# A change to a kernel

A Trainium2 kernel in raw Bass. Each change is traced through the code before it is run; then its result is given, and at the end why.

## The inputs

From the reference program:

~~~python
D_MODEL = 1024
BATCH = 1
SEQ = 512
DEPTH = 2
CHUNK = 64
MIX_WIDTH = D_MODEL
ATT_HEADS = 8
ATT_HEAD_DIM = 64
ATT_WIDTH = ATT_HEADS * ATT_HEAD_DIM
LEFT_CHUNKS = 8
BAND = (LEFT_CHUNKS + 1) * CHUNK
REL_CLIP = 256
RET_HEADS = 4
RET_HEAD_DIM = 128
RET_WIDTH = RET_HEADS * RET_HEAD_DIM
SPLIT_WIDTHS = (ATT_WIDTH, ATT_WIDTH, ATT_WIDTH, ATT_WIDTH,
                RET_WIDTH, RET_WIDTH, RET_WIDTH, RET_WIDTH)
IN_WIDTH = sum(SPLIT_WIDTHS)
EPS = 1e-6
ROPE_BASE = 10000.0
NEG_INF = -1e30
DEPTH_2 = 1
D_MIX = D_MODEL
N_MIXERS = 4
GROUP_W = D_MIX // N_MIXERS
HEAD_DIM = 64
N_HEADS_GROUP = GROUP_W // HEAD_DIM
QK_SCALE = HEAD_DIM ** -0.5
POOL_WINDOWS = (2, 4, 8, 16)
POOL_CH = GROUP_W // len(POOL_WINDOWS)
MAX_WINDOW = 16
RWKV_DECAY_LORA = 64
RWKV_A_LORA = 64
RWKV_GATE_LORA = 128
RWKV_COLS = 3 * GROUP_W + RWKV_DECAY_LORA + RWKV_A_LORA + RWKV_GATE_LORA
RWKV_GN_EPS = 64e-5
GLA_GATE_LORA = 16
GLA_GATE_TAU = 16.0
GLA_COLS = 4 * GROUP_W + GLA_GATE_LORA
def setup_inputs(seed=0):
    out = dict(first_inputs(seed))
    for name, value in second_inputs(seed + 1).items():
        if name != "x":
            out[name + "_2"] = value
    return out
def setup_inputs(seed=0):
    import zlib
    import numpy as np
    out = dict(_drawn_inputs(seed))
    spreads = {}
    factors = {'rel_bias': 6.771,
     'pool_b_2': 8.0,
     'rwkv_w2_2': 2.879,
     'rwkv_k_k_2': 15.825,
     'rwkv_ln_w_2': 2.683,
     'rwkv_ln_b_2': 29.314}
    for name, (base, spread) in spreads.items():
        noise = np.random.default_rng([zlib.crc32(name.encode()), seed]).standard_normal(out[name].shape)
        drawn = base * np.exp(spread * noise) if base else spread * noise
        out[name] = __import__('jax').numpy.asarray(drawn.astype(out[name].dtype))
    for name, factor in factors.items():
        out[name] = (out[name] * factor).astype(out[name].dtype)
    return out
~~~

## The kernel

This version passes the check below. Parts that the changes do not touch are left out, as marked.

~~~python
import itertools
import math
from contextlib import ExitStack
import concourse.bass as bass
import numpy as np
from concourse import mybir
F32 = mybir.dt.float32
F32R = mybir.dt.float32r
I32 = mybir.dt.int32
ALU = mybir.AluOpType
ACT = mybir.ActivationFunctionType
AX_X = mybir.AxisListType.X
P = 128
# ... lines 14 to 32 left out
ORDER = (32, 16, 8, 4, 2, 1, 64, 128, 256)
# ... lines 34 to 59 left out
MIXER = {"same_head": (0, 128), "before": (128, 64), "upto": (192, 64), "pairs": (256, 7 * 128),
# ... lines 61 to 72 left out
    SHARED_BY.update((_name, _sem) for _name in _names.split(","))
# ... lines 74 to 76 left out
        self.sems, self.count, self.at, self.bank = {}, {}, {}, {}
# ... lines 78 to 86 left out
    def of(self, name, *key):
        if self.known is None:
            return self.sem(name), 1
        name, value = self.known[(name, *key)]
        return self.sem(name), value
# ... lines 92 to 104 left out
    def wait_ge(self, sem, value):
        if value > self.seen.get(sem.name, 0):
            self.seen[sem.name] = value
            self.e.wait_ge(sem, value)
# ... lines 109 to 133 left out
        self.nc, self.names, self.at, self.end = nc, names, -(-at // 32) * 32, end
    def room(self, name, *shape, dt=F32):
        self.names[name] = self.names.get(name, 0) + 1
        size = -(-int(np.prod(shape)) * 4 // 32) * 32
# ... lines 138 to 142 left out
class Memory:
# ... lines 144 to 171 left out
        self.banks = [ctx.enter_context(nc.psum_tensor(f"bank{i}", [P, 512], F32)) for i in range(BANKS)]
# ... lines 173 to 175 left out
        for norm, at in ((FFN_NORM[0], self.gates_at), (FFN_NORM[1], self.scores_at)):
# ... lines 177 to 214 left out
    def mixers(self, region, rotary_at, xg_at, phase_at, end):
# ... lines 216 to 238 left out
        m.near = r.room("near", 4, TT * P)
# ... lines 240 to 278 left out
        at, n = COLS[name]
# ... lines 280 to 283 left out
        at = COLS[name][0] + i
        return self.cols[rows, at:at + 1]
    def table(self, name):
        at, n = MIXER[name]
        return self.mix.mixer[:, at:at + n]
    def pairs(self, m):
        n = LEVELS.index(m)
        return self.table("pairs")[:, n * P:(n + 1) * P]
    def chunk_pairs(self, m):
        n = LEVELS.index(m) - 1
        return self.table("chunk_pairs")[:, n * CHUNK:(n + 1) * CHUNK]
    def pair_mask(self, m, n_tiles):
        v = halves(self.pairs(m), m, True)
# ... lines 297 to 313 left out
def halves(ap, m, right, dims="p (n c) -> p n c"):
    v = ap.rearrange(dims, c=2 * m) if "t" not in dims else ap.rearrange(dims, t=TT, c=2 * m)
    at = slice(m, 2 * m) if right else slice(0, m)
    return v[:, :, at] if len(v.shape) == 3 else v[:, :, :, at]
# ... lines 318 to 338 left out
def tensor_engine(e, s, mem, units):
    p, of, bank = Engine(e, s), s.of, s.bank
    banks, x = mem.banks, mem.x
    emptied, held, turn, used = [None] * BANKS, set(), [0], [0]
    def take(key, freed_by):
        i = turn[0] % BANKS
        while i in held:
            turn[0] += 1
            i = turn[0] % BANKS
        turn[0] += 1
        if emptied[i]:
            p.wait_ge(*of(*emptied[i]))
        bank[key], emptied[i] = i, freed_by
        return i
    def again(old, key, freed_by):
        i = bank[old]
        p.wait_ge(*of(*emptied[i]))
        bank[key], emptied[i] = i, freed_by
        held.discard(i)
        return i
    def group(out, pairs, *signal):
        for n, (lhsT, rhs) in enumerate(pairs):
            made = e.matmul(out, lhsT, rhs, start=n == 0, stop=n == len(pairs) - 1)
# ... lines 362 to 377 left out
    def feature_major(key, freed_by, n_units, k_tiles, rhs, made):
        i, k = take(key, freed_by), 0
# ... lines 380 to 391 left out
    def feature_pair(outs, k_tiles, rhs, made):
        two = [(key, take(key, freed_by), next_unit()) for key, freed_by in outs]
        for k in range(k_tiles):
            p.wait_ge(*of(*made(k)))
            for key, i, (n, high, low) in two:
# ... lines 397 to 400 left out
    def feature_steps(key, freed_by, k_tiles, rhs, made):
        i = take(key, freed_by)
# ... lines 403 to 459 left out
        for k, (made, squares) in enumerate(sums):
# ... lines 461 to 491 left out
    def layer(n):
        m = mem.layers[n]
        p.mark("TensorE at", "layer", n)
        def projected(name, f, *freed_by):
            feature_major((name, n, f), freed_by, 1, KT, xg, xg_low(n))
# ... lines 497 to 538 left out
        def filler():
            for name, f in [("qk", f) for f in QK_ORDER[2:]] + [("ag", f) for f in range(4)]:
                freed_by = "qk landed" if name == "qk" else "ag scaled"
                yield from feature_steps((name, n, f), (freed_by, n, f), KT, xg, xg_low(n))
# ... lines 543 to 597 left out
        for _ in filling:
            pass
        out = {}
        for step, (g, half, pair) in enumerate(OUT_STEPS):
            two = (4 * g + 2 * pair, 4 * g + 2 * pair + 1)
            if step == 3:
                held.difference_update(last_banks)
            if half:
                out.update((f, take(("out", n, f), ("out added", n, f))) for f in two)
                held.update(out[f] for f in two)
            i_unit, high, low = next_unit()
            for f in two:
                for key in range(4):
                    c = blk((f % 2) * 4 + key)
                    p.wait_ge(*(of("ret low", n, TT - 1) if half else of("att low", n, key)))
                    last = three_passes(banks[out[f]][:, :], (high[:, c], low[:, c]), m.y(4 * half + key),
                                        half == 1 and key == 0, half == 0 and key == 3)
                if f % 2:
                    last.then_inc(*p.up("weights used", i_unit))
                    if not half:
                        p.mark("out", n, f)
                elif not half:
                    last.then_inc(*p.up("out", n, f))
            if not half:
                held.difference_update(out[f] for f in two)
    def feed_forward(w):
        m, n = mem.ffn[w], FFN_NORM[w]
        p.mark("TensorE at", "ffn", w)
        order = [(what, f) for f in range(FT) for what in ("gate", "up")]
        def project(what, f):
            feature_major((what, w, f), (what + " scaled", w, f), 1, KT, xg, xg_low(n))
        first = 0 if n == MID_NORM else 2
        if first:
            feature_pair([((what, w, f), (what + " scaled", w, f)) for what, f in order[:2]], KT, xg, xg_low(n))
        for what, f in order[first:AHEAD]:
            project(what, f)
        (mid_sums() if n == MID_NORM else rms_sums(n))
        project(*order[AHEAD])
        (mid_spread() if n == MID_NORM else rms_spread(n))
        for what, f in order[AHEAD + 1:]:
            project(what, f)
        p.mark("xg read", n)
        output_product(n, 3, FT, lambda k: (m.h_high[:, k, :], m.h_low[:, k, :]),
                       lambda k: ("h low", w, k))
    def keep_busy(n):
        i = take(("unread", turn[0]), None)
        for _ in range(n):
            e.matmul(banks[i][:, :], mem.ones, mem.inv_rms, start=True, stop=True)
    def warm():
        i = take(("unread", turn[0]), None)
        p.wait_ge(*of("unread ones"))
        for _ in range(6):
            e.matmul(banks[i][:, :], mem.ones, mem.cos, start=True, stop=True)
    def mixers():
        m, n = mem.mix, MIX_NORM
        p.mark("TensorE at", "mixers")
        def projected(name, f, *freed_by):
            feature_major((name, f), freed_by, 1, KT, xg, xg_low(n))
        projected("pool in", 0, "pool in landed", 0)
        projected("pool in", 1, "pool in landed", 1)
        rms_norm(n)
        def pool_outputs():
            for f in range(2):
                for r in (slice(0, 64), slice(64, 128)):
                    i = take(("pool out", f, r.start), ("y pool", f, r.start))
                    p.wait_ge(*of("pooled"))
                    group(banks[i][r, :], [(m.pool_w[r, f, :], m.window[r, f, :])], "pool out", f, r.start)
        def linear_attention(name, fill):
            q2, k2, c2, v2 = m.operands[name]
            fill(0)
            p.wait_ge(*of("decay summed", name, 1))
            for two in HEAD_PAIRS:
                out = [take(("near", name, h), ("near", name, h)) for h in two]
                for t in range(TT):
                    for h, i in zip(two, out):
                        r, g = head_tile(h)
                        made = e.matmul(banks[i][:, blk(t)], k2[r, g, blk(t)], q2[r, g, blk(t)], start=True, stop=True)
                        if t == TT - 1:
                            made.then_inc(*p.up("near product", name, h))
            def scores(n):
# ... lines 678 to 690 stand in the diff
                    for two in HEAD_PAIRS:
                        out = [take(("pairs", name, n, h), ("far", name, n, h)) for h in two]
                        for k in range(2):
                            for h, i in zip(two, out):
                                r, g = head_tile(h)
                                if size == 128:
                                    made = e.matmul(banks[i][:, blk(k)], x2[r, g, blk(2 * k)], x2[r, g, blk(2 * k + 1)],
                                                    start=True, stop=True)
                                else:
                                    made = e.matmul(banks[i][:, k * 256:(k + 1) * 256], x2[r, g, blk(k)],
                                                    x2[r, g, 256:512], start=True, stop=True)
                                if k:
                                    made.then_inc(*p.up("pairs", name, n, h))
                p.mark("factors read", name, n)
            for n in range(len(ORDER)):
                if n + 1 < len(ORDER):
                    fill(n + 1)
                if name == "gla" and n == len(ORDER) - 1:
                    fill(len(ORDER))
                    keep_busy(2)
                scores(n)
            if name == "hgrn":
                fill(len(ORDER))
            last = len(ORDER) - 1
# ... lines 715 to 720 stand in the diff
                    for h in HEADS:
                        v_cols = slice(h * 64, (h + 1) * 64)
                        products = [(m.near[:, near_slot(h), blk(t)], v2[:, t, v_cols])]
                        if t % 2:
                            products.append((m.far[:, h, blk(t // 2)], v2[:, t - 1, v_cols]))
                        if t >= 2:
                            for key in range(2):
                                at = 256 + key * 256 + (t - 2) * P
                                products.append((m.far[:, h, at:at + P], v2[:, key, v_cols]))
                        at = (t % 2) * G + h * 64
                        group(banks[i][:, at:at + 64], products, "mixed", name, half)
        for f in range(2):
            projected("hgrn q", f, "hgrn q landed", f)
            projected("hgrn k", f, "hgrn k landed", f)
        p.wait_ge(s.loads("mixer tables"), 16 * 6)
        def gla_steps():
            i = take(("gla a",), ("gla a landed",))
            p.wait_ge(*of("gla weights"))
            for k in range(KT):
                r = slice(k % 4 * 32, k % 4 * 32 + 32)
                made = e.matmul(banks[i][r, :], m.gla_w[:, k, :], x[:, k, :], start=k < 4, stop=k >= 4)
            made.then_inc(*p.up("gla a"))
            for f in range(2):
                projected("gla q", f, "gla q landed", f)
                yield
                if f == 0:
                    for part in range(2):
                        i = take(("gla gate", part), ("gla sized", part))
                        p.wait_ge(*of("gla a landed"))
                        group(banks[i][:, :], [(m.gla_w2[:, blk(part)], m.ga)], "gla gate", part)
                projected("gla k", f, "gla k landed", f)
                yield
        values_h, others, values_g = token_major("v", "hgrn", 1, n), gla_steps(), token_major("v", "gla", 1, n)
        def fill_hgrn(n):
            if n == 0:
                next(values_h)
                next(values_h)
                pool_outputs()
            else:
                next(values_h if n < 3 else others if n < 7 else values_g)
        linear_attention("hgrn", fill_hgrn)
        def rwkv_steps():
            for f in range(8):
                projected("rwkv", f, "rwkv landed", f)
                yield
        def operand_steps():
            for f in range(2):
                for what, r in (("sigma", slice(0, 64)), ("a gate", slice(64, 128))):
                    i = take((what, f), (what, f))
                    p.wait_ge(*of("rwkv tanh"))
                    group(banks[i][:, :], [(m.lora[r, 0, blk(f)], m.mixed[r, 6, :])], what + " in", f)
            i = take(("key norm",), ("key floored",))
            p.wait_ge(*of("key squares"))
            for t in range(TT):
                for f in range(2):
                    at = 4 * t + 2 * f
                    group(banks[i][:, at:at + 2], [(m.key_sq[:, f, blk(t)], mem.table("same_head")[:, 0:P:64])], "key norm")
            yield
            yield
            for f in range(2):
                i = take(("key turned", f), ("key scaled", f))
                p.wait_ge(*of("key spread"))
                transposes(i, [flat(m.key_sq)[:, blk(2 * t + f)] for t in range(TT)], "key turned", f)
            yield
            for half in range(2):
                i = take(("gate out", half), ("g tok", half))
                p.wait_ge(*of("rwkv sigmoid"))
                for j in range(2):
                    group(banks[i][:, j * G:(j + 1) * G], [(m.mixed[:, 7, blk(2 * half + j)], m.lora[:, 1, :])],
                          "gate out", half)
            yield
        projections, operand_prep = rwkv_steps(), operand_steps()
        def fill_gla(n):
            if n < 2:
                if n == 0:
                    next(values_g)
                next(projections)
            elif n < 6:
                next(projections)
                if n in (2, 4):
# ... lines 801 to 812 left out
    def inverse(m):
        operand_of = {"AT": "kkE", "X": "kkE", "A_ak": "kI", "M_rk": "rE", "M_rb": "rE"}
        def gram(what, two, left, right):
            out = [take((what, h), {"AT": ("XT made", 2, h), "X": ("X made", 2, h)}.get(what, (what, h))) for h in two]
            p.wait_ge(*of(operand_of[what]))
            for t in range(TT):
                for c in (0, 1):
                    for h, i in zip(two, out):
# ... lines 821 to 826 left out
        def per_chunk(key, freed_by, left, right, out):
            i = take(key, freed_by)
# ... lines 829 to 848 left out
        for two in HEAD_PAIRS:
            gram("AT", two, m.bI, m.kkE)
            if not two[0]:
                bonus_sums(0)
                bonus_sums(1)
            gram("X", two, m.kkE, m.bI)
            if not two[0]:
                bonus_sums(2)
                bonus_sums(3)
            for t in two:
                turn_operands(t)
        held.discard(bonus)
        def side_products():
            for two in HEAD_PAIRS:
                gram("A_ak", two, m.kI, m.kkE)
                yield
                for h in two:
# ... lines 866 to 871 left out
                gram("M_rk", two, m.kI, m.rE)
                yield
                gram("M_rb", two, m.bI, m.rE)
                yield
        side = side_products()
        for size in (2, 4, 8, 16, 32):
            half_of = lambda ap, right, size=size: lambda t, c: halves(ap[rows_of(c), in_chunk(t)], size, right)
# ... lines 879 to 904 left out
        for two in HEAD_PAIRS:
            for h in two:
# ... lines 907 to 909 left out
            f = two[0] // 2
            out = [take(("W2T product", f, c), ("W2T", 2 * f + c)) for c in (0, 1)]
            for t in range(TT):
                for h in two:
# ... lines 914 to 1017 left out
def vector_engine(e, s, mem, units):
    v, of, x = Engine(e, s), s.of, mem.x
    done, used = [0], [0]
    def bank(*key):
        return mem.banks[s.bank[key]]
# ... lines 1023 to 1289 left out
        use()
    def feed_forward(w):
        m, n = mem.ffn[w], FFN_NORM[w]
        fence("ffn", w)
        use()
        if n == MID_NORM:
            for f in range(1, KT):
                weigh_square(f)
                if f in (3, 5):
                    use()
            use()
            mid_norm()
        else:
            use(AHEAD - 1)
            rms_norm(n)
        use()
        for f in range(FT):
            b = f % 2
            use(units_at(f))
            if n == MID_NORM and 1 <= f <= KT:
                layers_normed(f - 1)
            v.wait_ge(*of("gate", w, f))
            v.wait_ge(*of("rms ready", n))
            tt(m.gate[:, b, :], bank("gate", w, f)[:, :], mem.inv_rms, ALU.mult, "gate scaled", w, f)
            v.wait_ge(*of("up", w, f))
            tt(m.up[:, b, :], bank("up", w, f)[:, :], mem.inv_rms, ALU.mult, "up scaled", w, f)
            if f == 0:
                use()
            v.wait_ge(*of("silu", w, f))
            tt(m.up[:, b, :], m.gate[:, b, :], m.up[:, b, :], ALU.mult, "gated", w, f)
            v.wait_ge(*of("h high", w, f))
            tt(m.h_low[:, f, :], m.up[:, b, :], m.h_high[:, f, :].bitcast(F32), ALU.subtract, "h low", w, f)
        output_product(n, 3, 0.5)
    def mixers():
        m, n, small = mem.mix, MIX_NORM, mem.small
        fence("mixers")
        use(2)
        rms_norm(n)
        memset(m.p_in[:, :, 0:m.pad], 0.0, *STEP)
        tt(small[:, 168:170], mem.columns("pool_b"), mem.columns("pool_scale"), ALU.mult, "pool shift")
        v.wait_ge(*of("rms ready", n))
        for f in range(2):
            v.wait_ge(*of("pool in", f))
            tt(m.p_in[:, f, m.pad:], bank("pool in", f)[:, :], mem.inv_rms, ALU.mult, "pool in landed", f)
        def linear_attention(name, fill, mix):
            q2, k2, c2, v2 = m.operands[name]
            y = m.y_tok[name]
            for f in range(2):
                scan(c2[:, f, :], c2[:, f, :], "decay summed", name, f)
            def sides(n):
                return [halves(flat(ap), ORDER[n], side) for ap in (c2, m.E2[n % 2]) for side in (False, True)]
            def logs(n):
                size = ORDER[n]
                cl, cr, el, er = sides(n)
                nb = SEQ // size
                if size > 64:
                    right = halves(flat(c2), size // 2, True)
                    last = halves(flat(c2), size // 2, False)[:, :, size // 2 - 1:size // 2]
                    v.wait_ge(*of("exp factor", name, n - 1))
                    tt(right, right, last.to_broadcast([P, 2 * nb, size // 2]), ALU.add, *STEP)
                border = cl[:, :, size - 1:size].to_broadcast([P, nb, size])
                if n >= 2:
                    v.wait_ge(*of("factors read", name, n - 2))
                elif name == "gla":
                    v.wait_ge(*of("factors read", "hgrn", len(ORDER) - 1 - n))
                if size < 64:
                    tt(el, border, cl, ALU.subtract, *STEP)
                    tt(er, cr, border, ALU.subtract, "log factor", name, n)
                else:
                    tt(el, border, cl, ALU.subtract, "log factor", name, n)
            def factors(n):
                exps, k_and_q = by_halves(flat(m.E2[n % 2]), flat(k2), flat(q2), ORDER[n])
                v.wait_ge(*of("exp factor", name, n))
                tt(exps, exps, k_and_q, ALU.mult, "factors", name, n)
            logs(0)
            fill(0)
            factors(0)
            for h in HEADS:
                v.wait_ge(*of("near product", name, h))
                tt(tiles(m.near[:, near_slot(h), :]), tiles(bank("near", name, h)[:, :]), over_tiles(mem.ident), ALU.mult,
# ... lines 1370 to 1376 stand in the diff
                    near = flat(m.near[:, 2 * k:2 * k + 2, :]).rearrange("p (t n c) -> p t n c", t=2 * TT, c=2 * size)
                    v.wait_ge(*of("pairs", name, n, k))
                    v.wait_ge(*v.before())
                    e.copy_predicated(near[:, :, :, size:], mem.pair_mask(size, 2 * TT).bitcast(I32),
                                      data).then_inc(*v.up("pairs taken", name, n, k))
            for n in range(len(ORDER)):
                mix(n)
                if n + 1 < len(ORDER):
# ... lines 1385 to 1391 stand in the diff
                    fill(n + 1)
            fill(len(ORDER))
            mix(len(ORDER))
            def finish():
                squares = groups_of(flat(k2 if name == "hgrn" else mem.square), G)
                v.wait_ge(*of("mixed landed", name, 1))
                tt(squares, y, y, ALU.mult, *STEP)
                width = G if name == "hgrn" else 64
                n_norms = TT * G // width
                ms = small[:, 128:128 + n_norms]
                split = lambda ap: ap.rearrange("p t (h d) -> p (t h) d", d=width)
                reduce(ms, split(squares), "mean square", name)
                yield
                v.wait_ge(*of("root", name))
                recip(ms, ms, *STEP)
                tt(split(y), split(y), ms.unsqueeze(2).to_broadcast([P, n_norms, width]), ALU.mult, *STEP)
                v.wait_ge(*of("gate bent", name))
                tt(y, y, v2[:, :, G:], ALU.mult, "y made", name)
                yield
            return finish
        def value_steps(name):
            for u in range(KT // 2):
                use()
                yield
        lb, e_lb, keep_lb = small[:, 160:162], small[:, 162:164], small[:, 164:166]
        logits = mem.cols[:, COLS["lb_logits"][0]:COLS["lb_logits"][0] + 2]
        tt(e_lb, logits, logits, ALU.subtract, "lb centred")
        v.wait_ge(*of("lb raised"))
        recip(lb, e_lb, *STEP)
        tt(e_lb, e_lb, lb, ALU.mult, *STEP)
        tt(lb, e_lb, e_lb, ALU.subtract, *STEP)
        ts(keep_lb, lb, -1.0, 1.0, ALU.mult, ALU.add, *STEP)
        q2, k2, c2, _ = m.operands["hgrn"]
        low = m.E2[0]
        for f in range(2):
            use()
            v.wait_ge(*of("hgrn q", f))
            tt(q2[:, f, :], bank("hgrn q", f)[:, :], mem.inv_rms, ALU.mult, "hgrn q landed", f)
            use()
            v.wait_ge(*of("hgrn k", f))
            tt(k2[:, f, :], bank("hgrn k", f)[:, :], mem.inv_rms, ALU.mult, "hgrn k landed", f)
            v.wait_ge(*of("hgrn silu", f))
            v.wait_ge(*of("hgrn sigmoid", f))
            ts(c2[:, f, :], c2[:, f, :], keep_lb[:, f:f + 1], lb[:, f:f + 1], ALU.mult, ALU.add, *STEP)
            ts(k2[:, f, :], c2[:, f, :], -1.0, 1.0, ALU.mult, ALU.add, *STEP)
            ts(low[:, f, :], c2[:, f, :], 2.0 ** -60, None, ALU.max, ALU.bypass, *STEP)
            ts(c2[:, f, :], c2[:, f, :], 1e-30, 2.0 ** -60, ALU.max, ALU.min, "forget", f)
        v.wait_ge(s.loads("mixer tables"), 16 * 6)
        v.wait_ge(*of("hgrn logs"))
        tt(c2, c2, low, ALU.add, *STEP)
        def gla_steps():
            q2, k2, c2, v2 = m.operands["gla"]
            v.wait_ge(*of("gla a"))
            tt(m.ga, bank("gla a")[:, :], mem.inv_rms, ALU.mult, "gla a landed")
            for f in range(2):
                use()
                v.wait_ge(*of("gla q", f))
                stt(q2[:, f, :], bank("gla q", f)[:, :], 0.125, mem.inv_rms, ALU.mult, ALU.mult, "gla q landed", f)
                yield
                if f == 0:
                    for part in range(2):
                        v.wait_ge(*of("gla gate", part))
                        ts(c2[:, part, :], bank("gla gate", part)[:, :], mem.col("gla_b", part), 0.0, ALU.add, ALU.min,
                           "gla low", part)
                use()
                v.wait_ge(*of("gla k", f))
                tt(k2[:, f, :], bank("gla k", f)[:, :], mem.inv_rms, ALU.mult, "gla k landed", f)
                if f:
                    v.wait_ge(*of("gla logs"))
                    tt(flat(c2), flat(c2), flat(v2[:, 0:2, :]), ALU.subtract, *STEP)
                yield
        values_h, others, values_g = value_steps("hgrn"), gla_steps(), value_steps("gla")
        def fill_hgrn(n):
            if n == 0:
                next(values_h)
                next(values_h)
            else:
                next(values_h if n < 3 else others if n < 7 else values_g)
        finish_hgrn = linear_attention("hgrn", fill_hgrn, lambda n: None)
        mu = mem.cols[:, COLS["rwkv_mu"][0]:COLS["rwkv_mu"][0] + 8]
# ... lines 1472 to 1536 left out
    def inverse(m, finish_gla):
# ... lines 1538 to 1555 left out
        def side_products():
            for two in HEAD_PAIRS:
                for h in two:
# ... lines 1559 to 1564 left out
                for h in two:
                    masked("M_rk", m.M_rk[:, h, :], h, mem.table("upto"))
                yield
                for h in two:
# ... lines 1569 to 1571 left out
        for size in (2, 4, 8, 16, 32):
            def update(what, ap, right, h):
                part = halves(ap, size, right)
# ... lines 1575 to 1689 left out
def scalar_engine(e, s, mem, units, t):
    a, of, x = Engine(e, s), s.of, mem.x
    done, used = [0], [0]
    def bank(*key):
        return mem.banks[s.bank[key]]
    def act(out, in_, *signal, func=ACT.Identity, scale=1.0, bias=0.0, accum=None):
        if a.last:
            a.wait_ge(*a.before())
        e.activation(out, in_, func, bias=bias, scale=scale, accum_out=accum).then_inc(*a.up(*signal))
# ... lines 1699 to 1730 left out
        before = TIME_BEFORE.get(norm)
# ... lines 1732 to 1862 left out
            if j:
                a.wait_ge(*of("att out", n, j - 1))
            act(heads(m.inverse), small[:, at:at + 8].unsqueeze(2).to_broadcast([P, 8, 64]), "inverses spread", n, j)
        def inverse_rows(j):
            a.wait_ge(*of("inverses", n, j))
            act(m.inverse, bank("inverses", n, j)[:, :], "inverse rows", n, j)
        negate_strips(0, 1, 2, 3)
        filling = filler()
        for step in range(len(ATT_STEPS) + 2):
            if step < len(ATT_STEPS):
                scores(*ATT_STEPS[step])
                for _ in range(FILL_STEPS[step]):
                    next(filling, None)
            if step == 6:
                negate_strips(4, 5)
            if step == 10:
                negate_strips(6, 7)
            if step >= TT and step % TT == 0:
                spread_inverses(step // TT - 1)
            if 1 <= step <= len(ATT_STEPS):
                turn_probs(*ATT_STEPS[step - 1])
            if step < TT:
                turn_output(step)
            if TT < step < len(ATT_STEPS) and step % TT == 1:
                inverse_rows(step // TT - 1)
        for _ in filling:
            pass
        use()
        for j in range(4):
            a.wait_ge(*of("ag scaled", n, j))
            act(m.feat["ag"][:, j, :], m.feat["ag"][:, j, :], "ag bent", n, j, func=ACT.Silu)
        inverse_rows(3)
        for j in range(4):
            a.wait_ge(*of("att gated", n, j))
            act(m.att_high[:, j, :], m.raw_y[:, j, :], "att high", n, j)
        last = len(OUT_STEPS) - 1
        for step, (g, half, pair) in enumerate(OUT_STEPS):
            if 0 < step < last:
                use()
            if not half:
                for f in (4 * g + 2 * pair, 4 * g + 2 * pair + 1):
                    xg_high(NEXT_NORM[n], f)
                    if f == KT - 1:
                        use()
                    square(NEXT_NORM[n], f)
    def feed_forward(w):
        m, n = mem.ffn[w], FFN_NORM[w]
        fence("ffn", w)
        use(AHEAD)
        (mid_root() if n == MID_NORM else rms_root(n))
        use()
        rms_ready(n)
        if n == MID_NORM:
            mid_ready()
        use()
        for f in range(FT):
            b = f % 2
            use(units_at(f))
            a.wait_ge(*of("gate scaled", w, f))
            act(m.gate[:, b, :], m.gate[:, b, :], "silu", w, f, func=ACT.Silu)
            a.wait_ge(*of("gated", w, f))
            act(m.h_high[:, f, :], m.up[:, b, :], "h high", w, f)
        output_product(n, 3)
    def mixers():
        m, n, small = mem.mix, MIX_NORM, mem.small
        fence("mixers")
        use(2)
        rms_norm(n)
        def linear_attention(name, fill):
            q2, k2, c2, v2 = m.operands[name]
            def factor(n):
                size, x2 = ORDER[n], m.E2[n % 2]
                cr = halves(flat(c2), size, True)
                el, er = (halves(flat(x2), size, side) for side in (False, True))
                scale = 1.0 if name == "hgrn" else 1.0 / 16
                a.wait_ge(*of("log factor", name, n))
                if size < 64:
                    act(flat(x2), flat(x2), "exp factor", name, n, func=ACT.Exp, scale=scale)
                else:
                    act(er, cr, *STEP, func=ACT.Exp, scale=scale)
# ... lines 1943 to 1948 stand in the diff
                for h in HEADS:
                    a.wait_ge(*of("pairs", name, n, h))
                    act(m.far[:, h, at], bank("pairs", name, n, h)[:, 0:at.stop - at.start], "far", name, n, h)
            if name == "hgrn":
                fill(0)
                factor(0)
            else:
                factor(0)
                fill(0)
            for n in range(len(ORDER)):
                if n + 1 < len(ORDER):
                    factor(n + 1)
                    fill(n + 1)
                elif name == "gla":
                    fill(n + 1)
                scores(n)
            if name == "hgrn":
                fill(len(ORDER))
            for half in range(2):
                a.wait_ge(*of("mixed", name, half))
                if name == "gla" and half:
                    preset("XT", m.XT)
                act(m.y_tok[name][:, 2 * half:2 * half + 2, :], groups_of(bank("mixed", name, half)[:, :], G),
                    "mixed landed", name, half, scale=0.125 if name == "hgrn" else 1.0)
                if name == "gla" and not half:
                    a.wait_ge(*of("factors read", "gla", len(ORDER) - 1))
                    preset("X", m.X)
            def finish():
                width = G if name == "hgrn" else 64
                ms = small[:, 128:128 + TT * G // width]
                a.wait_ge(*of("mean square", name))
                act(ms, ms, "root", name, func=ACT.Sqrt, scale=1.0 / width, bias=EPS)
            return finish
        def bend_gate(name):
            gate = m.operands[name][3][:, :, G:]
            a.wait_ge(*of(landed("v", TT - 1), name, TT - 1))
            act(gate, gate, "gate bent", name, func=ACT.Sigmoid if name == "hgrn" else ACT.Silu)
        def value_steps(name):
            for u in range(KT // 2):
                use()
                if u == KT // 2 - 1:
                    a.wait_ge(*of("v", name))
                    for i in range(TT):
                        act(m.operands[name][3][:, i, :], bank("v", name, i)[:, :], "v landed by S", name, i,
                            scale=mem.inv_rms_t[:, i:i + 1])
                yield
        e_lb = small[:, 162:164]
        a.wait_ge(*of("lb centred"))
        act(e_lb, e_lb, "lb raised", func=ACT.Exp)
        q2, k2, c2, _ = m.operands["hgrn"]
        low = m.E2[0]
        for f in range(2):
            use()
            a.wait_ge(*of("hgrn q landed", f))
            act(q2[:, f, :], q2[:, f, :], "hgrn silu", f, func=ACT.Silu)
            use()
            a.wait_ge(*of("hgrn k landed", f))
            act(c2[:, f, :], k2[:, f, :], "hgrn sigmoid", f, func=ACT.Sigmoid)
        a.wait_ge(s.loads("mixer tables"), 16 * 6)
        a.wait_ge(*of("forget", 1))
        act(flat(low), flat(low), *STEP, func=ACT.Ln)
        act(flat(c2), flat(c2), "hgrn logs", func=ACT.Ln, scale=2.0 ** 60)
        def gla_steps():
            v2 = m.operands["gla"][3]
            use()
            yield
            use()
            for f in range(2):
                a.wait_ge(*of("gla low", f))
                act(v2[:, f, :], bank("gla gate", f)[:, :], "gla sized", f, func=ACT.Abs, bias=mem.col("gla_b", f))
            sizes = flat(v2[:, 0:2, :])
            act(sizes, sizes, *STEP, func=ACT.Exp, scale=-1.0)
            yield
            use()
            act(sizes, sizes, "gla logs", func=ACT.Ln, bias=1.0)
            yield
            use()
            bend_gate("hgrn")
            yield
        values_h, others, values_g = value_steps("hgrn"), gla_steps(), value_steps("gla")
# ... lines 2029 to 2104 left out
    def inverse(m, finish_gla):
# ... lines 2106 to 2112 left out
        def side_products():
            for two in HEAD_PAIRS:
                yield
                for h in two:
# ... lines 2117 to 2123 left out
        for size in (2, 4, 8, 16, 32):
# ... lines 2125 to 2215 left out
    g, of = Engine(e, s), s.of
# ... lines 2217 to 2312 left out
        for size in (2, 4, 8, 16, 32):
# ... lines 2314 to 2332 left out
    q, of, x = Engine(e, s), s.of, mem.x
# ... lines 2334 to 2363 left out
def constants():
# ... lines 2365 to 2377 left out
        at, n = MIXER[name]
# ... lines 2379 to 2384 left out
    put("pairs", np.stack([pair(m, r, c) for m in LEVELS], 1).astype(f32))
# ... lines 2386 to 2457 left out
~~~

## The check

Each version is built for the chip and then run in the instruction-level simulator with its race detector on. The run must end, and the outputs must be finite and agree with the reference within bounds. A version can fail by a data race, a semaphore race, a deadlock, NaN or inf, wrong values, a read of memory that it has not written, or a refusal by the build. The simulator fills memory that was never written with NaN and refuses most reads of bytes that still belong to an earlier tile. The race detector takes semaphore waits and drains, with what follows from them, as order. Queue order serves between TensorE's matmuls and transposes, except in the row-tile case below; on another engine it does not order a compute instruction's write after an earlier compute instruction's read, whatever the distance. It also counts as data races, when nothing orders them, two engines on one PSUM bank and 32-partition quadrant, reads included; two matmuls from different row tiles of one tiling mode into one bank and quadrant; and two Pool instructions in which different Q7 cores both read or both write the same 16 partitions, the cores being counted from each operand's start partition. A wait on an engine's compute instruction covers its earlier compute instructions. Most reads of SBUF or PSUM bytes last written under another tensor's name are refused, padding included.

## Change 1, to the kernel above

~~~diff
--- before.py
+++ after.py
@@ -678,13 +678,18 @@
                 size, x2 = ORDER[n], m.E2[n % 2]
                 p.wait_ge(*of("factors", name, n))
                 if size <= 64:
-                    two = [take(("pairs", name, n, k), ("pairs taken", name, n, k)) for k in range(2)]
+                    freed_by = "pairs copied" if size == 64 else "pairs taken"
+                    two = [take(("pairs", name, n, k), (freed_by, name, n, k)) for k in range(2)]
                     for g in range(2):
                         for t in range(TT):
                             for k, i in enumerate(two):
                                 et, at = x2[64 * k:64 * k + 64, g, blk(t)], g * G + t * 64
-                                made = e.matmul(banks[i][:, at:at + 64].rearrange("p (n c) -> p n c", c=size), et,
-                                                halves(et, size, True), start=True, stop=True)
+                                if size == 64:
+                                    made = e.matmul(banks[i][0:64, at:at + 64], et[:, 0:64], et[:, 64:128],
+                                                    start=True, stop=True)
+                                else:
+                                    made = e.matmul(banks[i][:, at:at + 64].rearrange("p (n c) -> p n c", c=size), et,
+                                                    halves(et, size, True), start=True, stop=True)
                                 if g and t == TT - 1:
                                     made.then_inc(*p.up("pairs", name, n, k))
                 else:
@@ -715,6 +720,7 @@
             for half in range(2):
                 i = take(("mixed", name, half), ("mixed landed", name, half))
                 p.wait_ge(*of("near done", name))
+                p.wait_ge(*of("pairs copied", name, ORDER.index(64), 1))
                 p.wait_ge(*of("far", name, last - 1 + half, 3))
                 p.wait_ge(*of(landed("v", 3), name, 3))
                 for t in (2 * half, 2 * half + 1):
@@ -1370,7 +1376,7 @@
                    "near", name, h)
             def scores(n):
                 size = ORDER[n]
-                if size > 64:
+                if size >= 64:
                     return
                 for k in range(2):
                     data = bank("pairs", name, n, k)[:, :].rearrange("p (t n c) -> p t n c", t=2 * TT, c=size)
@@ -1385,7 +1391,7 @@
                     logs(n + 1)
                 if n:
                     scores(n - 1)
-                    if ORDER[n - 1] == 64:
+                    if ORDER[n] == 64:
                         v.mark("near done", name)
                 if n + 1 < len(ORDER):
                     factors(n + 1)
@@ -1943,6 +1949,13 @@
                     act(el, el, "exp factor", name, n, func=ACT.Exp, scale=scale)
             def scores(n):
                 size = ORDER[n]
+                if size == 64:
+                    a.wait_ge(*of("pairs taken", name, n - 1, 1))
+                    for k in range(2):
+                        near = m.near[0:64, 2 * k:2 * k + 2, :].rearrange("p h (t c) -> p (h t) c", c=P)
+                        a.wait_ge(*of("pairs", name, n, k))
+                        act(near[:, :, 64:], bank("pairs", name, n, k)[0:64, :].rearrange("p (t c) -> p t c", c=64),
+                            "pairs copied", name, n, k)
                 if size <= 64:
                     return
                 at = slice(0, 256) if size == 128 else slice(256, 768)
~~~

### Trace

1. Hunks in the diff's order.
 - TensorE `scores`: at size 64 the two banks are freed by "pairs copied" instead of "pairs taken", and the matmul becomes 64 by 64 into `banks[i][0:64, at:at + 64]`.
 - TensorE "mixed": one more wait, "pairs copied" at `ORDER.index(64)`, k = 1.
 - VectorE `scores`: returns for size 64 as well, so no masked copy at that level.
 - VectorE loop: the "near done" mark moves to `ORDER[n] == 64`.
 - ScalarE `scores`: at size 64 it waits for "pairs taken" of n - 1 and for "pairs", and copies banks into `m.near[0:64, ...]`, signalling "pairs copied".

2. Indices. ORDER is (32, 16, 8, 4, 2, 1, 64, 128, 256), so size 64 is n = 6, and n - 1 = 5 is size 1. `ORDER.index(64)` is 6. The ScalarE wait names ("pairs taken", name, 5, 1), which VectorE still produces, since size 1 is below 64. The name "pairs copied" is signalled for (name, 6, 0) and (name, 6, 1), exactly the keys that `take` and "mixed" ask for. How `sem` treats a name outside SHARED_BY stands in left-out lines; nothing printed shows a refusal.

3. Are the matmul operands legal and equal in value? `et` is x2[64k:64k+64, g, blk(t)], 64 by 128. The old right operand `halves(et, 64, True)` has n = 1 and columns 64:128, which is the new `et[:, 64:128]`. The old left operand was all 128 columns, giving 128 output rows; the new one gives rows 0:64. Contraction is 64 rows at partition 0 or 64, output starts at partition 0, and 64 output columns fit one bank. For g = 0, t = 0 the columns are 0:64; for g = 0, t = 3, 192:256; for g = 1, t = 3, 256 + 192 = 448 to 512. Every matmul is a lone start-and-stop group on disjoint columns, so bits cleared by a later start lose nothing. Operands and values agree.

4. Do two row tiles meet in one bank? k = 0 reads row tile 0 and writes bank two[0]; k = 1 reads row tile 64 and writes bank two[1]. `take` advances `turn` between them, so the banks differ. The next owner goes through `take`, which waits on `emptied[i]`, now "pairs copied". Row tiles remain apart.

5. What lies in rows 64:128 of those banks? Old contents, unwritten by this level. The only readers of that pair of banks are VectorE's `scores`, which now returns first, and the ScalarE copy, which reads `[0:64, :]`. No stale or unwritten row is read.

6. Does the copy drop the mask safely? VectorE wrote `near[:, :, :, 64:]` only where the pair mask was set. With blocks of 128, a level-64 pair couples a left-half row with a right-half column, hence rows 0:64 and columns 64:128: the whole rectangle. The constant's body `pair(m, r, c)` is left out, but the left-times-right operands admit that meaning. Smaller levels couple positions within one aligned block of 2 × size, at most 64, so none of their results belong in this rectangle, and the identity product leaves zeros there. Rows 64:128 of the right columns hold the smaller levels' results and are not touched. An unconditional write is therefore equivalent.

7. Layout of the copy. `m.near[0:64, 2k:2k+2, :]` is [64, 2, 512]; "p h (t c) -> p (h t) c" with c = 128 gives [64, 8, 128], mergeable because 4 × 128 = 512 is the slot stride. `[:, :, 64:]` is [64, 8, 64]. The bank side `[0:64, :]` with c = 64 is [64, 8, 64]. Block index is 4g + t on both: G is 256, so at / 64 = 4g + t. For k = 1, g = 1, t = 2 the bank columns are 384:448 (block 6), landing in slot 3, columns 256 + 64 to 384. This is the old placement. Identity with scale 1 and bias 0 on fp32 changes nothing, and ScalarE may read PSUM and write SBUF. Shapes agree.

8. Write after write on `near`. VectorE's last write there is "pairs taken" (5, 1); the earlier ones precede it on that engine and a wait covers them. `a.wait_ge(*of("pairs taken", name, n - 1, 1))` comes before both copies. After the move, VectorE writes `near` no more in this pass. For gla, VectorE's first `near` write waits for "near product" of gla, issued by TensorE after hgrn's "mixed", which itself waits for "pairs copied". That chain orders hgrn's copies and reads before gla's overwrite.

9. Does "mixed" see everything? The mark at VectorE trip n = 6 follows `scores(5)`, so "near done" covers size 1, k = 1. The added wait on k = 1 covers k = 0, earlier on ScalarE. The "far" wait follows these copies on ScalarE too. Reads of `m.near` are closed on both writers.

10. Can the ScalarE wait close a cycle? At trip 6 ScalarE does factor(7), fill(7), then scores(6). It needs VectorE's scores(5), run at VectorE trip 6 after logs(7) and before factors(7). logs(7) needs "exp factor" 6 and "factors read" 5, both earlier. It also needs TensorE's scores(6), which follows TensorE's fill(7) and needs "factors" 6 from VectorE trip 5. Could TensorE's fill(7) or its bank takes need something ScalarE does after scores(6)? The next ScalarE work is factor(8), which waits "log factor" 8; logs(8) waits `"factors read", name, n - 2`, meaning level 6. So ScalarE could not get past factor(8) before TensorE's scores(6) previously either. VectorE's factors(7) needs ScalarE's factor(7), which precedes the new wait. No cycle appears, even with part of the gla fill unseen.

11. Bank release. A later `take` of a pairs-6 bank waits for ScalarE trip 6. Formerly it waited for VectorE trip 7, after logs(8). The new release needs nothing that comes after TensorE's scores(6). TensorE stalls cannot starve it.

12. Waits lost with the VectorE copy. VectorE no longer waits on "pairs" 6. Its next write into that E2 buffer is logs(8), with its own `"factors read", name, n - 2`, marked after scores(6). Its in-place update of c2 waits on "exp factor". No printed line waits on "pairs taken" of level 6 now.

13. ScalarE neighbours. `act` waits on `a.before()`, so fill(7), both copies and factor(8) are serial. While ScalarE reads bank two[0], TensorE may write two[1], a different bank. VectorE touches neither.

14. Forecast. No fault was found. The riskiest access is ScalarE's write into `near` beside VectorE's predicated writes, closed by `a.wait_ge(*of("pairs taken", name, n - 1, 1))`, with TensorE's reads closed by the added "pairs copied" wait. What remains open is the unseen treatment of a new semaphore name. The version is expected to pass.

Verdict before the run: it passes the check (chance of passing: 88 in 100).

### Result

The version passed the check.

## Why change 1 passed

A near version failed with a data race:

~~~text
RaceCondition: Single-core race (core 0)
WRITE(sb_near_1_139) without proper synchronization with prior op WRITE(sb_near_1_139) which is DVE instruction #716, but this WRITE is only synchronized with DVE instructions through #715.
Prior Instruction I-11058 : DVE CopyPredicated wait:S[log_factor]>=8 out=[dt.float32@sb_near_1_139_set+1:[[2048, 128], [2, 512]]] in=[dt.int32@sb_mixer_1_120_set+1025:[[2176, 128], [0, 8], [2, 64]], dt.float32@bank3_set:[[512, 128], [1, 512]]]  update:S[pairs_taken]++1
[cut]
~~~

From that version to this one:

~~~diff
--- before.py
+++ after.py
@@ -1951,5 +1951,5 @@
                 size = ORDER[n]
                 if size == 64:
-                    a.wait_ge(*of("near", name, 3))
+                    a.wait_ge(*of("pairs taken", name, n - 1, 1))
                     for k in range(2):
                         near = m.near[0:64, 2 * k:2 * k + 2, :].rearrange("p h (t c) -> p (h t) c", c=P)
~~~

The place most easily broken is ScalarE's new write into `m.near[0:64, ...]`, bytes VectorE's masked copies also write. `a.wait_ge(*of("pairs taken", name, n - 1, 1))` keeps it right: n - 1 = 5 is size 1, VectorE's last level, and by the stated check a wait on an engine's compute instruction covers its earlier compute instructions.

The near version waited on `a.wait_ge(*of("near", name, 3))`, only the identity product. Its message names CopyPredicated #716, with step 2, count 512, offset 1: size 1, k = 0. ScalarE was ordered only through #715, likely the `logs(7)` subtraction, since `factor(7)` waits "log factor" 7 and #716 itself waits `log_factor` >= 8. VectorE runs `scores(5)` after `logs(7)`, so the sizes before it were already covered and size 1 was open. The mask is likely clear in ScalarE's rectangle, yet the message counts the operands' bytes, 64:128 included.

The rule comes from the message and the check: two engines' writes to the same bytes need a wait between them. TensorE's reads are closed by "near done", marked after `scores(5)`, and the added "pairs copied" wait. In the old kernel VectorE made both writes, and `v.wait_ge(*v.before())` ordered them.

On a chip. No chip run of this version is shown, and a pass in the simulator leaves that open.

The trace in hindsight. The forecast was right. Step 8 decided it: it found the last VectorE writer, ("pairs taken", 5, 1), and the wait before both copies; the near version's message bears this out. Step 2 left the handling of the new name "pairs copied" to left-out lines, step 6 guessed the mask from `pair(m, r, c)`, whose body is left out, and step 10 left part of the gla fill unseen; the pass settles all three for the simulator. Step 8 did not note that `factor(7)`'s wait on "log factor" already covered the sizes before 1, so the new wait is needed for the size 1 copies alone.

To carry over. When a write moves to another engine, find the last instruction of the old engine that writes any of the same bytes, masked elements included, and check that the new wait names that one or a later compute instruction of that engine, not the first writer.
